# A change to a kernel

A Trainium2 kernel in raw Bass. Each change is traced through the code before it is run; then its result is given, and at the end why.

## The inputs

From the reference program:

~~~python
D_MODEL = 1024
BATCH = 1
SEQ = 128
DEPTH = 2
DEC_BATCH = 1
DEC_SEQ = 512
PAST_LEN = 128
GRID_W = 64
N_HEADS = 8
N_KV = 2
HEAD_DIM = 64
GQA = N_HEADS // N_KV
WINDOW = 128
BLOCK = 128
ATT_SCALE = HEAD_DIM ** -0.5
ROPE_BASE = 10000.0
ROPE_PAIRS = HEAD_DIM // 4
DN_HEADS = 4
DK = 128
DV = 128
DN_CONV = 5
CHUNK = 64
N_DIR = 2
ATT_Q = N_HEADS * HEAD_DIM
ATT_KV = N_KV * HEAD_DIM
DN_QK = DN_HEADS * DK
DN_V = DN_HEADS * DV
DN_CONV_CH = 2 * DN_QK + DN_V
MIX_WIDTH = ATT_Q + DN_V
IN_DIM = ATT_Q + 2 * ATT_KV + DN_CONV_CH + DN_V + 2 * N_DIR * DN_HEADS
SPLIT_POINTS = (ATT_Q, ATT_Q + ATT_KV, ATT_Q + 2 * ATT_KV, ATT_Q + 2 * ATT_KV + DN_CONV_CH,
                ATT_Q + 2 * ATT_KV + DN_CONV_CH + DN_V,
                ATT_Q + 2 * ATT_KV + DN_CONV_CH + DN_V + N_DIR * DN_HEADS)
N_EXPERTS = 16
N_GROUPS = 4
EXPERTS_PER_GROUP = N_EXPERTS // N_GROUPS
TOP_K = 2
D_FF = 512
EPS = 1e-6
kernel_name = "hybrid_swa_gdn_grouped_moe_diffusion_step"
~~~

The reference program's inputs, by name, type and shape:

~~~text
x_prompt: float32 [1, 128, 1024]
x_sample: float32 [1, 512, 1024]
cache_k: float32 [1, 2, 128, 2, 64]
cache_v: float32 [1, 2, 128, 2, 64]
state_dn: float32 [1, 2, 2, 4, 128, 128]
c: float32 [1, 1024]
c_ctx: float32 [1024]
w_ada: float32 [2, 1024, 6144]
b_ada: float32 [2, 6144]
norm_attn: float32 [2, 1024]
norm_ffn: float32 [2, 1024]
w_in: float32 [2, 1024, 2832]
conv_w: float32 [2, 5, 1536]
a_log: float32 [2, 2, 4]
dt_bias: float32 [2, 2, 4]
q_norm: float32 [2, 64]
k_norm: float32 [2, 64]
sink: float32 [2, 8]
o_norm: float32 [2, 128]
w_out: float32 [2, 1024, 1024]
router_w: float32 [1024, 16]
router_bias: float32 [16]
w_gate: float32 [2, 16, 1024, 512]
w_up: float32 [2, 16, 1024, 512]
w_down: float32 [2, 16, 512, 1024]
~~~

## The kernel

This version passes the check below. Parts that the changes do not touch are left out, as marked.

~~~python
from contextlib import ExitStack
import concourse.bass as bass
from concourse import mybir
import numpy as np
ALU = mybir.AluOpType
ACT = mybir.ActivationFunctionType
AX = mybir.AxisListType
F32 = mybir.dt.float32
I32 = mybir.dt.int32
F32R = mybir.dt.float32r
P = 128
D = 1024
KD = D // P
# ... lines 14 to 16 left out
NT = (SEQ + DEC_SEQ) // P
T = NT * P
GRID_W = 64
NH, NKV, HD = 8, 2, 64
GQA = NH // NKV
NDIR, DH, DK = 2, 4, 128
# ... lines 23 to 25 left out
ATT_Q, ATT_KV = NH * HD, NKV * HD
# ... lines 27 to 32 left out
FF = 512
KF = FF // P
# ... lines 35 to 37 left out
HB = 64
# ... lines 39 to 42 left out
ZERO = 256
BIG = 1e30
LINE = 2 + SEQ + 4 + DEC_SEQ + 2
OUTL = LINE - 4
# ... lines 47 to 71 left out
    at, cols, out = 0, {}, []
# ... lines 73 to 86 left out
class Phase:
    def __init__(self, nc, ctx, name, l=0):
        self.nc, self.ctx, self.name, self.l, self.sems, self.soft = nc, ctx, name, l, [], []
    def sb(self, name, shape, dt=F32):
        return self.ctx.enter_context(self.nc.sbuf_tensor(f"{self.name}_{name}_{self.l}", shape, dt))
    def sem(self, name):
        s = self.ctx.enter_context(self.nc.semaphore(f"{self.name}_{name}_{self.l}"))
# ... lines 94 to 105 left out
class Chain:
    def __init__(self, eng, sem):
        self.eng, self.sem, self.n = eng, sem, 0
    def link(self, ins):
        self.n += 1
        ins.then_inc(self.sem, 1)
# ... lines 112 to 116 left out
class Modulation:
    ROUNDS, COLS, STRIP = 3, 2048, 32
    def __init__(self, ph, G, A, l, slots, banks, tag):
        self.G, self.A, self.l, self.slots, self.banks = G, A, l, slots, banks
# ... lines 121 to 131 left out
        A, l = self.A, self.l
# ... lines 133 to 146 left out
    def pe_item(self, pe, n):
# ... lines 148 to 151 left out
        bank = self.banks[r % len(self.banks)]
# ... lines 153 to 169 left out
    def store(self, eng):
        eng.wait_ge(self.row_ready, self.READY)
        dst = self.A.mod_rows[self.l].rearrange("c (r j n) -> c r j n", j=4, n=512)
        for j in range(4):
            eng.dma_start(dst[:, :, j, :], self.rows[self.STRIP * j:self.STRIP * j + 2, :, :]).then_inc(self.rows_out, 16)
        eng.wait_ge(self.rows_out, 16 * 4)
def setup_phase(nc, A, G, layers):
    with ExitStack() as ctx:
        ph = Phase(nc, ctx, "setup")
# ... lines 179 to 189 left out
        def _(sp):
            sp.dma_start(crow[0:KD, :], A.c_ctx.rearrange("(k p) -> k p", p=P)).then_inc(c_in, 16)
            sp.dma_start(crow[KD:2 * KD, :], A.c.rearrange("a (k p) -> (a k) p", p=P)).then_inc(c_in, 16)
            sp.dma_start(G.c("ident"), A.consts[:, G.const_cols["ident"][0]:G.const_cols["ident"][1]]).then_inc(const_in, 16)
# ... lines 194 to 219 left out
        def _(pe):
            pe.wait_ge(const_in, 16)
            pe.wait_ge(act_c, 1)
            pe.transpose(G.ps[:, 0, 0:2 * KD], csig[:, :], G.c("ident")[0:2 * KD, 0:2 * KD]).then_inc(pe_c, 1)
# ... lines 224 to 240 left out
            dve.tensor_copy(G.eyeb[:, :], G.c("ident"))
# ... lines 242 to 245 left out
class Adaln:
    def __init__(self, ph, G, A, l, which, hT, rows, junk):
        self.ph, self.G, self.A, self.l, self.which, self.hT = ph, G, A, l, which, hT
# ... lines 249 to 261 left out
    def act_stats(self, act):
        G = self.G
        for t in range(NT):
            if t:
                act.wait_ge(self.sq, t)
            act.activation(self.junk, G.x[:, t, :], ACT.Square, accum_out=self.ss[:, t:t + 1]).then_inc(self.sq, 1)
# ... lines 268 to 271 left out
    def act_take(self, act, t):
        act.wait_ge(self.turned, 2 * t + 1)
        act.activation(self.hT[:, 0:4, t * P:(t + 1) * P], self.G.ps[:, 2 * (t % 2), :].rearrange("p (k n) -> p k n", k=4),
                       ACT.Copy).then_inc(self.act_took, 1)
    def dve_tile(self, dve, t):
        G, c, b = self.G, int(t > 0), t % self.nrow
# ... lines 278 to 294 left out
    def pe_tile(self, pe, t):
# ... lines 296 to 299 left out
        for half in range(2):
            for k in range(4):
                at = (4 * half + k) * P
                tr = pe.transpose(self.G.ps[:, 2 * (t % 2) + half, k * P:(k + 1) * P],
                                  self.rows[:, t % self.nrow, at:at + P], self.G.c("ident"))
            tr.then_inc(self.turned, 1)
def projection_phase(nc, l, A, G, M):
    QKH = NH + NKV
    NQK = 2 * DH
    with ExitStack() as ctx:
        ph = Phase(nc, ctx, "projection", l)
        hT = ph.sb("hT", [P, KD, T])
        RS, RC = 2, 2
# ... lines 313 to 315 left out
        flat = lambda a: a[:, :, :].rearrange("p a b -> p (a b)")
        ada = Adaln(ph, G, A, l, 0, hT, flat(G.z)[:, 0:2 * D].rearrange("p (a n) -> p a n", a=2), flat(cvs)[:, 0:D])
        cwr = ph.sb("cwr", [NCONV * CT, P])
        cwT = ph.sb("cwT", [P, NCONV * CT])
# ... lines 320 to 325 stand in the diff
        sq = shift[:, 0:2 * OUTL].rearrange("p (a n) -> p a n", a=2)
        sqh = shift[:, 0:2 * QKH * HD].rearrange("p (a n) -> p a n", a=2)
        rn = scale[:, 0:OUTL]
        rt = scale[:, OUTL:OUTL + 4 * QKH * PAIRS].rearrange("p (a h n) -> p a h n", a=4, h=QKH)
        QG, KVG, C0G, ABG, ZG = 0, 1, 2, 5, 6
        groups = [(Q0, 512), (ATT_Q, 256)] + [(CONV0 + 512 * n, 512) for n in range(3)] + [(AB0, 16), (Z0, 512)]
        loaded = [ph.sem(f"in_loaded{i}") for i in range(RS)]
        names = ("cw_in small_in ctx_in cw_turned cw_ready pads chan chan_taken conv_step conv_done silu_done rowp row_taken "
                 "chain head_sq head_ss head_ln head_rs k_rows prepped kv_out turn_p turn_a turn_v norm_sq_done ss_p norm_ln_done "
# ... lines 335 to 341 stand in the diff
            bank = G.ps[:, 4 + n % 4, :]
            if n < NT:
                ins = op(M.qT[:, :, n * P:(n + 1) * P], bank.rearrange("p (k n) -> p k n", k=4), **kw)
            else:
                ins = op(M.kT[:, (n - NT) * P:(n - NT + 1) * P], bank[:, 0:P], **kw)
            ins.then_inc(s_[sem], 1)
        segs = [(0, SEQ, 1), (LAT, DEC_SEQ, 0)]
        with nc.Block() as block:
            @block.sync
            def _(sp):
                src = A.w_in[l:l + 1].rearrange("a (k p) n -> p (a k) n", p=P)
                ada.load(sp)
                for g, (c0, n) in enumerate(groups):
# ... lines 355 to 359 left out
                    sp.dma_start(ring[:, g % RS, :, 0:n], src[:, :, c0:c0 + n]).then_inc(loaded[g % RS], 16)
                    if g == 1:
                        sp.dma_start(cwr[:, :], A.conv_w[l:l + 1].rearrange("a i (c p) -> (a i c) p", p=P)).then_inc(s_["cw_in"], 16)
                        sp.dma_start(gain[:, 0:NH, :], A.q_norm[l:l + 1, :].unsqueeze(1).to_broadcast([P, NH, HD])).then_inc(s_["small_in"], 16)
                        sp.dma_start(gain[:, NH:, :], A.k_norm[l:l + 1, :].unsqueeze(1).to_broadcast([P, NKV, HD])).then_inc(s_["small_in"], 16)
                        sp.dma_start(dtb[:, :], A.dt_bias[l:l + 1].rearrange("a d h -> a (d h)").to_broadcast([P, NDIR * DH])).then_inc(s_["small_in"], 16)
# ... lines 366 to 373 stand in the diff
                pool.memset(raw[:, :, :], 0.0).then_inc(s_["pads"], 1)
            @block.tensor
            def _(pe):
# ... lines 377 to 396 left out
                pe.transpose(G.ps[:, 7, 0:NCONV * CT], cwr[:, :], G.c("ident")[0:NCONV * CT, 0:NCONV * CT]).then_inc(s_["cw_turned"], 1)
# ... lines 398 to 412 left out
                for n in range(NTURN):
                    if n >= 4:
                        pe.wait_ge(s_["turn_v" if n % 2 else "turn_a"], (n - 4) // 2 + 1)
# ... lines 416 to 425 stand in the diff
                rows(ABG, range(NT))
                pe.wait_ge(s_["chan_taken"], 2 * CT)
                for t in range(NT):
# ... lines 429 to 443 left out
                for which, sem, taken in ((2, "vt_p", "v_taken"), (1, "kt_p", "k_taken")):
                    for t in range(NT):
# ... lines 446 to 449 left out
                        for h in range(DH):
                            tr = pe.transpose(G.ps[:, 2 * (which - 1) + t % 2, h * P:(h + 1) * P],
                                              G.qkvT[:, which * DH + h, tok0(t):tok0(t) + P], G.c("ident"))
                        tr.then_inc(s_[sem], 1)
            @block.scalar
            def _(act):
# ... lines 456 to 463 stand in the diff
                    act.activation(dst, src, ACT.Copy).then_inc(s_["row_taken"], 1)
                def silu(ct):
                    act.wait_ge(s_["conv_done"], ct + 1)
                    act.activation(G.qkvT[:, ct, :], cvs[:, ct % RC, :], ACT.Silu).then_inc(s_["silu_done"], 1)
                def square(ct):
                    if ct >= 2:
                        act.wait_ge(s_["ss_p"], ct - 1)
                    act.activation(sq[:, ct % 2, :], G.qkvT[:, ct, :], ACT.Square).then_inc(s_["norm_sq_done"], 1)
# ... lines 472 to 483 left out
                    take_row(r)
                act.wait_ge(s_["row_taken"], 2 * NT)
                act.wait_ge(ada.h_ready, NT)
# ... lines 487 to 493 stand in the diff
                act.activation(rs[:, :, :], rs[:, :, :], ACT.Exp, scale=-0.5).then_inc(s_["head_rs"], 1)
                act.wait_ge(s_["pads"], 1)
                for ct in range(CT):
# ... lines 497 to 499 left out
                    act.activation(raw[:, ct % RC, 2 + LAT:2 + LAT + DEC_SEQ], G.ps[:, 2 * (ct % 2), :], ACT.Copy)\
                       .then_inc(s_["chan_taken"], 1)
                    act.activation(raw[:, ct % RC, 2:2 + SEQ], G.ps[:, 2 * (ct % 2) + 1, 0:P], ACT.Copy)\
# ... lines 503 to 505 left out
                for n in range(0, NTURN, 2):
                    take_turn(act.activation, act, n, "turn_a", func=ACT.Copy)
# ... lines 508 to 515 left out
                act.activation(nb[:, :, :], G.ab[:, :, NDIR * DH:], ACT.Exp, scale=-1.0).then_inc(s_["nbexp"], 1)
# ... lines 517 to 530 left out
                for t in range(NT):
                    act.wait_ge(s_["vt_p"], t + 1)
                    act.activation(M.vrow[:, t, :], G.ps[:, 2 + t % 2, :], ACT.Copy).then_inc(s_["v_taken"], 1)
            @block.vector
            def _(dve):
                ch = Chain(dve, s_["chain"])
                def conv(ct):
# ... lines 538 to 540 left out
                    for i in range(NCONV):
                        w = cwT[:, i * CT + ct:i * CT + ct + 1]
                        src, out = raw[:, ct % RC, i:i + OUTL], cvs[:, ct % RC, :]
                        if i:
                            dve.wait_ge(s_["conv_step"], ct * (NCONV - 1) + i)
                            ins = dve.scalar_tensor_tensor(out=out, in0=src, scalar=w, in1=out, op0=ALU.mult, op1=ALU.add)
                        else:
                            ins = dve.tensor_scalar(out, src, w, None, ALU.mult)
                        ins.then_inc(s_["conv_done" if i == NCONV - 1 else "conv_step"], 1)
                def head_sums():
                    for t in range(NT):
                        dve.wait_ge(s_["head_sq"], t + 1)
# ... lines 553 to 555 left out
                    dve.tensor_scalar(ss[:, :, :], ss[:, :, :], 1.0 / HD, EPS, ALU.mult, ALU.add).then_inc(s_["head_ss"], 1)
                def head_rows(t):
# ... lines 558 to 561 left out
                    ins = dve.tensor_tensor(heads_of(t), heads_of(t), gain[:, :, :], ALU.mult)
                    if t == 0:
                        ins.then_inc(s_["k_rows"], 1)
# ... lines 565 to 569 left out
                    for ax in range(2):
# ... lines 571 to 578 left out
                        ins = dve.tensor_tensor(x1, rt[:, 2], rt[:, 3], ALU.add)
                        if ax:
                            ins.then_inc(s_["prepped"], 1)
# ... lines 582 to 612 left out
                for d in range(NDIR):
                    ch.link(dve.tensor_copy(M.beta[:, d, :, :], nb[:, :, d * DH:(d + 1) * DH]))
                    ins = dve.tensor_scalar(M.g[:, d, :, :], hi[:, :, d * DH:(d + 1) * DH], -1.0, None, ALU.mult)
                    if d:
                        ins.then_inc(s_["g_ready"], 1)
# ... lines 618 to 634 left out
def mixer_phase(nc, l, A, G, M):
    LV = len(LEVELS)
    PAIRN = NT * GQA
    PER = GQA
    assert PAIRN == PER * NT
    with ExitStack() as ctx:
        ph = Phase(nc, ctx, "mixer", l)
        E = ph.sb("decay", [P, 2, DH, P])
        Bt, BtL = ph.sb("Bt", [P, 2, DH, HB]), ph.sb("BtL", [P, DH, HB])
        QK = ph.sb("QK", [P, 2, DH, P])
        X = ph.sb("X", [P, 2, DH, HB])
        Y = ph.sb("Y", [P, 2, DH, HB])
        T1 = ph.sb("T1", [P, 2, DH, HB])
        T1L = ph.sb("T1L", [P, DH, HB])
        NTb = ph.sb("NTb", [P, 2, 2, DH, HB])
# ... lines 650 to 662 stand in the diff
        def tiles(s):
            return (0, 0) if s == 0 else (s, NT - s)
        def at(s, d):
# ... lines 666 to 671 stand in the diff
            return sum(not first_visit(a, b) for a in range(NT) for b in range(2) if (a, b) <= (s, d))
        def pair(n):
            t, j = n // GQA, n % GQA
            run = [0] if t == 0 else [x for x in (t - 1, t, t + 1) if 1 <= x < NT] + [NT]
            return t, j, run
        flat = lambda a: a.rearrange("p h n -> p (h n)")
        half = lambda b: slice(HB * b, HB * (b + 1))
        bank = lambda b: G.ps[:, b, :].rearrange("p (h n) -> p h n", h=DH)
        blocks = lambda b, c=0: G.ps[:, b, 256 * c:256 * (c + 1)].rearrange("p (h n) -> p h n", h=DH)
        with nc.Block() as block:
            @block.sync
            def _(sp):
# ... lines 684 to 686 left out
                if l == 0:
                    dst = A.y_table.rearrange("(p c) n -> p (c n)", p=P).rearrange("p (m n) -> p m n", n=ZERO)
                    sp.dma_start(dst, G.zero[:, :].unsqueeze(1).to_broadcast([P, MAXC * D // ZERO, ZERO])).then_inc(G.y_zero, 16)
# ... lines 690 to 694 left out
            def _(pool):
# ... lines 696 to 699 left out
                for s in range(NT):
                    tt, st = tiles(s), 0 if s == 0 else 1
                    for d in range(2):
                        pool.wait_ge(s_["b_done"], at(s, d))
                        masked(1, d, 1).then_inc(s_["n1_done"], 1)
                    for v in range(LV):
                        for d in range(2):
                            if v == 1:
                                pool.wait_ge(s_["y0_done"], at(s, d))
                            if v >= 2:
                                pool.wait_ge(s_["t1_p"], lev(s, v - 2, d))
                            masked(v % 2, d, LEVELS[v]).then_inc(s_["nt_done"], 1)
                    for d in range(2):
# ... lines 713 to 718 left out
                        pool.tensor_tensor(Sg[:, d], S[:, st, d], col(M.gtot[:, d, tt[d], :]), ALU.mult).then_inc(s_["sg_done"], 1)
# ... lines 720 to 726 left out
            def _(pe):
                def scores(n):
# ... lines 729 to 735 left out
                    if t:
# ... lines 737 to 740 left out
                        for kv in range(NKV):
                            for m, x in masks:
                                a = run.index(x) * P
                                mm = pe.matmul(G.ps[:, 4 + kv, a:a + P], G.eyeb[:, :], G.maskb[:, m, :], start=False,
                                               stop=((m, x) == masks[-1]))
                    mm.then_inc(s_["sc_p"], 1)
                def turn(n):
# ... lines 748 to 751 left out
                    for kv in range(NKV):
                        for i in range(len(run)):
                            tr = pe.transpose(G.ps[:, 6 + kv, i * P:(i + 1) * P], pr[:, kv, i * P:(i + 1) * P], G.c("ident"))
                    tr.then_inc(s_["pt_p"], 1)
                def values(n):
                    t, j, run = pair(n)
                    pe.wait_ge(s_["pt_taken"], n + 1)
                    if n == 0:
                        pe.wait_ge(s_["par_in"], 32)
# ... lines 761 to 767 stand in the diff
                def next_scores(n):
                    if n:
                        values(n - 1)
                    scores(n)
                def four(b, lhsT, rhs, sem):
                    for h in range(DH):
                        mm = pe.matmul(G.ps[:, b, h * P:(h + 1) * P], lhsT(h), rhs(h), start=True, stop=True)
                    mm.then_inc(s_[sem], 1)
                def eight(b, c, lhsT, rhs, sem):
                    for h in range(DH):
                        for r in range(2):
                            mm = pe.matmul(G.ps[half(r), b, 256 * c + h * HB:256 * c + (h + 1) * HB],
                                           lhsT(h)[half(r)], rhs(h)[half(r)], start=True, stop=True)
                    mm.then_inc(s_[sem], 1)
                for s in range(NT):
                    tt, st, n0 = tiles(s), 0 if s == 0 else 1, s * PER
                    kT = [lambda h, d=d: G.qkvT[:, DH + h, tok0(tt[d]):tok0(tt[d]) + P] for d in range(2)]
                    qT = [lambda h, d=d: G.qkvT[:, h, tok0(tt[d]):tok0(tt[d]) + P] for d in range(2)]
# ... lines 786 to 792 stand in the diff
                        for h in range(DH):
                            pe.matmul(G.ps[:, d, h * P:(h + 1) * P], M.g[:, d, tt[d], h:h + 1].to_broadcast([P, P]),
                                      G.c("lower" if d else "upper"), start=(h == 0), stop=False)
# ... lines 796 to 803 stand in the diff
                        pe.wait_ge(s_["y0_done"], at(s, d))
                        eight(d, 0, lambda h: Y[:, d, h, :], lambda h: G.c("eye"), "x0_p")
                    for v in range(LV):
                        for d in range(2):
                            pe.wait_ge(s_["nt_done"], lev(s, v, d))
                            if v == 0:
                                pe.wait_ge(s_["x0_done"], at(s, d))
                            else:
                                pe.wait_ge(s_["x_done"], lev(s, v - 1, d))
# ... lines 813 to 815 left out
                        if v == 3:
                            next_scores(n0 + 1)
                        for d in range(2):
                            pe.wait_ge(s_["t1_done"], lev(s, v, d))
# ... lines 820 to 826 stand in the diff
                    pe.wait_ge(s_["yf_done"], at(s, 0))
                    for h in range(DH):
                        for d in range(2):
                            mm = pe.matmul(G.ps[half(1 - d), 2, h * HB:(h + 1) * HB], BtL[half(d), h, :],
                                           X[half(d), d, h, :], start=True, stop=True)
# ... lines 832 to 836 left out
                    for d in range(2):
                        four(d, kT[d], lambda h: S[:, st, d, h, :], "ks_p")
                    pe.wait_ge(s_["t1l_done"], s + 1)
                    pe.wait_ge(s_["yf_done"], at(s, 1))
                    for h in range(DH):
                        for d in range(2):
                            mm = pe.matmul(G.ps[half(d), 3, h * HB:(h + 1) * HB], T1L[half(1 - d), h, :],
                                           YF[half(1 - d), d, h, half(1 - d)], start=True, stop=True)
# ... lines 845 to 847 left out
                    pe.wait_ge(s_["yo_done"], s + 1)
# ... lines 849 to 858 left out
                    for d in range(2):
                        pe.wait_ge(s_["w_done"], at(s, d))
                        four(d, lambda h: QK[:, d, h, :], lambda h: w[:, d, h, :], "qku_p")
# ... lines 862 to 865 left out
            def _(act):
                def exps(n):
# ... lines 868 to 870 left out
                    for kv in range(NKV):
                        ins = act.activation(pr[:, kv, 0:nk], G.ps[:, 4 + kv, 0:nk], ACT.Exp, bias=nm[:, kv:kv + 1],
                                             scale=ATT_SCALE, accum_out=rsum[:, kv:kv + 1])
                    ins.then_inc(s_["exp_done"], 1)
                def take(n):
                    nk = len(pair(n)[2]) * P
                    act.wait_ge(s_["pt_p"], n + 1)
                    act.activation(pT[:, :, 0:nk], G.ps[:, 6:8, 0:nk], ACT.Copy).then_inc(s_["pt_taken"], 1)
                for s in range(NT):
                    tt, n0 = tiles(s), s * PER
                    for d in range(2):
                        act.wait_ge(s_["r_p"], at(s, d))
                        for h in range(DH):
# ... lines 884 to 891 stand in the diff
                    for v in range(LV):
                        for d in range(2):
                            act.wait_ge(s_["t1_p"], lev(s, v, d))
                            act.activation(flat(T1[:, d]), G.ps[:, d, 0:256], ACT.Copy).then_inc(s_["t1_done"], 1)
# ... lines 896 to 901 left out
                    act.activation(flat(T1L[:, :, :]), G.ps[:, 2, 0:256], ACT.Copy, scale=-1.0).then_inc(s_["t1l_done"], 1)
                    take(n0 + 1)
                    for d in range(2):
                        act.wait_ge(s_["qs_p"], at(s, d))
                        for h in range(DH):
                            ins = act.activation(oz[:, d, h, :], G.ps[:, 2 + d, h * P:(h + 1) * P], ACT.Copy,
                                                 scale=M.ecum[:, d, tt[d], h:h + 1])
                        ins.then_inc(s_["oz_done"], 1)
                    exps(n0 + 2)
                    for d in range(2):
                        act.wait_ge(s_["u2_done"], at(s, d))
                        act.activation(flat(w[:, d]), G.ps[:, d, :], ACT.Copy).then_inc(s_["w_done"], 1)
# ... lines 914 to 917 left out
            def _(dve):
# ... lines 919 to 936 left out
                def norm(n):
# ... lines 938 to 941 left out
                    for kv in range(NKV):
                        ins = dve.tensor_scalar(pr[:, kv, 0:nk], pr[:, kv, 0:nk], rden[:, kv:kv + 1], None, ALU.mult)
                    ins.then_inc(s_["norm_done"], 1)
                for s in range(NT):
# ... lines 946 to 964 stand in the diff
                            dve.wait_ge(s_["xx_p"], lev(s, v, d))
                            if v == 0:
                                dve.wait_ge(s_["x0_done"], at(s, d))
                            else:
                                dve.wait_ge(s_["x_done"], lev(s, v - 1, d))
                            dve.tensor_tensor(X[:, d], X[:, d], blocks(d, 1), ALU.subtract).then_inc(s_["x_done"], 1)
                            dve.wait_ge(s_["yy_p"], lev(s, v, d))
                            if v:
                                dve.wait_ge(s_["y_done"], lev(s, v - 1, d, LV - 1))
                            else:
                                dve.wait_ge(s_["y0_done"], at(s, d))
                            if v < LV - 1:
                                dve.tensor_tensor(Y[:, d], Y[:, d], blocks(2 + d), ALU.subtract).then_inc(s_["y_done"], 1)
                            else:
                                if s == 0:
                                    dve.wait_ge(s_["yf_zero"], 1)
                                for b in range(2):
                                    ins = dve.tensor_tensor(YF[half(b), d, :, half(b)], Y[half(b), d], blocks(2 + d)[half(b)],
                                                            ALU.subtract)
                                ins.then_inc(s_["yf_done"], 1)
# ... lines 985 to 990 left out
                    for d in range(2):
                        ins = dve.tensor_copy(YF[half(d), d, :, half(1 - d)], blocks(3)[half(d)])
                    ins.then_inc(s_["yo_done"], 1)
# ... lines 994 to 999 left out
                    for d in range(2):
                        dve.wait_ge(s_["xz_p"], at(s, d))
                        dve.tensor_tensor(u2[:, d], bank(d), sc(M.dec, d), ALU.mult).then_inc(s_["u2_done"], 1)
                    norm(n0 + 2)
                    for d in range(2):
                        dve.wait_ge(s_["ds_p"], at(s, d))
                        dve.wait_ge(s_["sg_done"], at(s, d))
                        dve.tensor_tensor(S[:, st, d], Sg[:, d], bank(2 + d), ALU.add).then_inc(s_["st_done"], 1)
# ... lines 1008 to 1019 left out
def output_phase(nc, l, A, G, M):
    with ExitStack() as ctx:
        ph = Phase(nc, ctx, "output", l)
        KA = ATT_Q // P
# ... lines 1024 to 1033 left out
        turned, act_took, out_p, mul_done, x_done = (ph.sem(n) for n in ("turned", "act_took", "out_p", "mul_done", "x_done"))
        OB, NOB = 2, 6
        NR = 2 * NT
        with nc.Block() as block:
            @block.sync
            def _(sp):
                w = A.w_out[l:l + 1].rearrange("a k n -> (a k) n")
                for kv in range(NKV):
                    sp.dma_start(wo[kv * HD:(kv + 1) * HD, 0:KA, :],
                                 w[kv * GQA * HD:(kv + 1) * GQA * HD, :].rearrange("(j p) n -> p j n", p=HD)).then_inc(wa_in, 16)
                sp.dma_start(gain[:, :], A.o_norm[l:l + 1, :].to_broadcast([P, DK])).then_inc(par_in, 16)
                for k in range(2):
                    sp.dma_start(wo[:, KA + 2 * k:KA + 2 * k + 2, :],
                                 w[ATT_Q + 2 * k * P:ATT_Q + 2 * (k + 1) * P, :].rearrange("(k p) n -> p k n", p=P)).then_inc(wd_in, 16)
                sp.dma_start(gate[:, :, :], A.mod_rows[l][:, 2 * D:3 * D].partition_broadcast(P)).then_inc(gate_in, 16)
            @block.scalar
            def _(act):
                act.activation(sqb[:, :, :], M.o[:, :, :], ACT.Square).then_inc(sq_done, 1)
# ... lines 1052 to 1056 left out
                for t in range(NT):
                    act.wait_ge(turned, t + 1)
                    act.activation(mT[:, :, t * P:(t + 1) * P], G.ps[:, t % 2, :].rearrange("p (k n) -> p k n", k=DH),
                                   ACT.Copy).then_inc(act_took, 1)
            @block.vector
            def _(dve):
                ch = Chain(dve, chain)
                def add(r):
# ... lines 1065 to 1070 left out
                    dve.tensor_tensor(xs, xs, tmp[:, r % 2, :], ALU.add).then_inc(x_done, 1)
# ... lines 1072 to 1087 left out
            def _(pe):
                def part(r, first):
                    t, h = r // 2, r % 2
                    for k in range(KA) if first else range(KA, KD):
                        src = M.aT[:, k, :] if first else mT[:, k - KA, :]
# ... lines 1093 to 1095 left out
                def turn(t):
# ... lines 1097 to 1099 left out
                    for k in range(DH):
                        tr = pe.transpose(G.ps[:, t % 2, k * P:(k + 1) * P], M.o[:, t, k * P:(k + 1) * P], G.c("ident"))
                    tr.then_inc(turned, 1)
# ... lines 1103 to 1120 left out
        ph = Phase(nc, ctx, "router", l)
# ... lines 1122 to 1280 left out
def expert_phase(nc, l, A, G, R):
    with ExitStack() as ctx:
        ph = Phase(nc, ctx, "expert", l)
# ... lines 1284 to 1294 left out
        picked, g_p, u_p, xt_p, ht_p, y_p, half_used, w_hi_done, w_lo_done = (
# ... lines 1296 to 1312 left out
        with nc.Block() as block:
# ... lines 1314 to 1335 left out
            def _(pe):
                def turn(k, half):
                    if half == 0:
                        pe.wait_ge(gathered, k * 16 + 16)
                    for n in range(half * KD // 2, (half + 1) * KD // 2):
                        tr = pe.transpose(turned[:, n * P:(n + 1) * P], xg[:, n:D:KD], G.c("ident"))
                    if half:
                        tr.then_inc(xt_p, 1)
# ... lines 1344 to 1352 left out
                def chunk(e, k, last, final):
# ... lines 1354 to 1367 left out
                    for q in range(KF):
                        tr = pe.transpose(G.ps[:, 4, q * P:(q + 1) * P], hid[:, q:FF:KF], G.c("ident"))
                    tr.then_inc(ht_p, 1)
# ... lines 1371 to 1387 left out
            def _(act):
                def take(k):
                    act.wait_ge(xt_p, k + 2)
                    act.wait_ge(u_p, k + 1)
                    act.activation(x_hi[:, :], turned, ACT.Copy).then_inc(x_hi_done, 1)
                def split(j):
                    act.activation(w_hi[:, j, :], raw[:, j, :], ACT.Copy).then_inc(w_hi_done, 1)
# ... lines 1395 to 1398 left out
                act.activation(x_hi[:, :], turned, ACT.Copy).then_inc(x_hi_done, 1)
                for j in range(1, PIECES):
                    split(j)
                def chunk(e, k, last, final):
                    def next_hi(j):
                        if last and not final:
# ... lines 1405 to 1407 left out
                            elif j < 5:
                                act.wait_ge((g_p, u_p)[j // 2], k + (1 + j // 2))
# ... lines 1410 to 1412 left out
                    act.wait_ge(g_p, k + 1)
# ... lines 1414 to 1419 left out
                    act.activation(h_hi[:, :], G.ps[:, 4, :], ACT.Copy).then_inc(h_hi_done, 1)
# ... lines 1421 to 1425 left out
                    act.activation(y[:, 0:512], G.ps[:, 5, :], ACT.Copy).then_inc(ya, 1)
# ... lines 1427 to 1429 left out
                    dst = A.y_table.rearrange("(c p) n -> c p n", p=P)[bass.ds(k, 1)].rearrange("a p n -> p (a n)")
                    act.dma_start(dst, y[:, :]).then_inc(y_out, 16)
# ... lines 1432 to 1470 left out
def combine_phase(nc, l, A, G, R):
    with ExitStack() as ctx:
        ph = Phase(nc, ctx, "combine", l)
# ... lines 1474 to 1477 left out
        gate_in, first, both, gated, added = (ph.sem(n) for n in ("gate_in", "first", "both", "gated", "added"))
        with nc.Block() as block:
# ... lines 1480 to 1494 left out
            def _(act):
                for t in range(NT):
                    act.wait_ge(got[t % NBUF], 32 * (t // NBUF + 1))
                    act.activation(yy[:, t % NBUF, 0, :], yy[:, t % NBUF, 0, :], ACT.Copy, scale=R.gates[:, 0, t:t + 1]).then_inc(first, 1)
# ... lines 1499 to 1511 left out
def store_phase(nc, A, G):
    with ExitStack() as ctx:
        out = ctx.enter_context(nc.semaphore("x_out"))
# ... lines 1515 to 1522 left out
def build(nc, A, const_cols, n_const, layers=DEPTH):
    with ExitStack() as top:
        def sb(name, shape, dt=F32, ctx=top):
            return ctx.enter_context(nc.sbuf_tensor(name, shape, dt))
        G = Names()
        G.ps = top.enter_context(nc.psum_tensor("ps", [P, 8, 512], F32))
        G.const = sb("consts_sb", [P, n_const])
        G.c = lambda name: G.const[:, const_cols[name][0]:const_cols[name][1]]
        G.x = sb("x_sb", [P, NT, D])
        G.eps, G.lnq = sb("eps", [P, 1]), sb("lnq", [P, 1])
        G.zero = sb("zero", [P, ZERO])
        G.eyeb, G.maskb = sb("eye_bf", [P, P], BF16), sb("mask_bf", [P, 2, P], BF16)
        G.y_zero = top.enter_context(nc.semaphore("y_zero"))
        G.condT = sb("condT", [P, KD, Modulation.STRIP])
        G.const_cols = const_cols
        G.soft = {n: top.enter_context(nc.semaphore(n)) for n in
                  ("table_out", "scattered", "gathered", "y_got0", "y_got1", "y_got2")}
        A.mod_rows = [nc.dram_tensor(f"mod_rows{l}", [2, 6 * D], F32, kind="Internal").ap() for l in range(layers)]
        A.idx_table = nc.dram_tensor("idx_table", [MAXC * P, 1], I32, kind="Internal").ap()
        A.h_table = nc.dram_tensor("h_table", [T, D], F32, kind="Internal").ap()
        A.y_table = nc.dram_tensor("y_table", [MAXC * P, D], F32, kind="Internal").ap()
        setup_phase(nc, A, G, SETUP_LAYERS)
# ... lines 1545 to 1551 stand in the diff
                M.g, M.beta, M.cum, M.gtot, M.dec, M.ecum, M.bias = (
                    sb(f"dn_{n}_{l}", [P, NDIR, NT, DH], ctx=mixer) for n in ("g", "beta", "cum", "gtot", "dec", "ecum", "bias"))
                M.krow = sb(f"krow_{l}", [P, NT, DH * DK], ctx=mixer)
                M.vrow = sb(f"vrow_{l}", [P, NT, DH * DK], ctx=mixer)
                M.qT = sb(f"qT_{l}", [P, GQA, T], ctx=mixer)
                M.kT = sb(f"kT_{l}", [P, T + PAST], ctx=mixer)
                projection_phase(nc, l, A, G, M)
                M.aT = sb(f"attT_{l}", [P, GQA, T], ctx=mixer)
                M.o = sb(f"o_{l}", [P, NT, DNV], ctx=mixer)
                mixer_phase(nc, l, A, G, M)
                output_phase(nc, l, A, G, M)
            with ExitStack() as moe:
                R = Names()
                R.slots = sb(f"slots_{l}", [P, 2, NT], I32, ctx=moe)
                R.gates = sb(f"gates_{l}", [P, 2, NT], ctx=moe)
                R.chunks = sb(f"chunks_{l}", [P, NE], I32, ctx=moe)
                R.base = sb(f"chunk_base_{l}", [P, NE + 1], I32, ctx=moe)
                R.last = sb(f"last_chunk_{l}", [P, NE], I32, ctx=moe)
                R.idx = sb(f"slot_tokens_{l}", [P, MAXC], I32, ctx=moe)
                R.raw = sb(f"expert_raw_{l}", [P, PIECES, PIECE], ctx=moe)
# ... lines 1572 to 1594 left out
    A = Names()
    (A.x_prompt, A.x_sample, A.cache_k, A.cache_v, A.state_dn, A.c, A.c_ctx, A.w_ada, A.b_ada, A.norm_attn, A.norm_ffn,
     A.w_in, A.conv_w, A.a_log, A.dt_bias, A.q_norm, A.k_norm, A.sink, A.o_norm, A.w_out, A.router_w, A.router_bias,
     A.w_gate, A.w_up, A.w_down) = [args[name] for name in _INS]
    A.consts = args["consts"]
    A.y_prompt, A.y_sample, A.new_k, A.new_v, A.new_state = [args[name] for name, _ in _OUTS]
# ... lines 1601 to 1603 left out
~~~

## The check

Each version is built for the chip and then run in the instruction-level simulator with its race detector on. The run must end, and the outputs must be finite and agree with the reference within bounds. A version can fail by a data race, a semaphore race, a deadlock, NaN or inf, wrong values, a read of memory that it has not written, or a refusal by the build. The simulator fills memory that was never written with NaN and refuses most reads of bytes that still belong to an earlier tile. The race detector takes semaphore waits and drains, with what follows from them, as order. Queue order serves between TensorE's matmuls and transposes, except in the row-tile case below; on another engine it does not order a compute instruction's write after an earlier compute instruction's read, whatever the distance. It also counts as data races, when nothing orders them, two engines on one PSUM bank and 32-partition quadrant, reads included; two matmuls from different row tiles of one tiling mode into one bank and quadrant; and two Pool instructions in which different Q7 cores both read or both write the same 16 partitions, the cores being counted from each operand's start partition. A wait on an engine's compute instruction covers its earlier compute instructions. Most reads of SBUF or PSUM bytes last written under another tensor's name are refused, padding included.

## Change 1, to the kernel above

~~~diff
--- before.py
+++ after.py
@@ -320,6 +320,7 @@
         gain = ph.sb("qk_gain", [P, QKH, HD])
         ss, rs = ph.sb("qk_ss", [P, NT, QKH]), ph.sb("qk_rs", [P, NT, QKH])
         kctx = ph.sb("kctx", [P, ATT_KV])
+        qk = ph.sb("qk_rows", [P, NT, QKH * HD])
         dtb, alog = ph.sb("dt_bias", [P, NDIR * DH]), ph.sb("a_log", [P, NDIR * DH])
         xa, lo, hi, nb, lnb = (ph.sb(n, [P, NT, NDIR * DH]) for n in ("xa", "lo", "hi", "nb", "lnb"))
         shift, scale = flat(ada.shift), flat(ada.scale)
@@ -335,7 +336,7 @@
                  "rn_done normed x_ready e1 l1 ea nbexp lnb g_ready gc_p gc_read exps kt_p vt_p k_taken v_taken").split()
         s_ = {n: ph.sem(n) for n in names}
         def heads_of(t):
-            return G.qkv[:, t, 0:QKH * HD].rearrange("p (h d) -> p h d", d=HD)
+            return qk[:, t, 0:QKH * HD].rearrange("p (h d) -> p h d", d=HD)
         NTURN = 2 * NT + 1
         def take_turn(op, eng, n, sem, **kw):
             eng.wait_ge(s_["turn_p"], n + 1)
@@ -366,8 +367,8 @@
                         sp.dma_start(alog[:, :], A.a_log[l:l + 1].rearrange("a d h -> a (d h)").to_broadcast([P, NDIR * DH])).then_inc(s_["small_in"], 16)
                         sp.dma_start(kctx[:, :], A.cache_k[0, l:l + 1].rearrange("a s k d -> (a s) (k d)")).then_inc(s_["ctx_in"], 16)
                 sp.wait_ge(s_["k_rows"], 1)
-                sp.dma_start(A.new_k[0, l:l + 1].rearrange("a s k d -> (a s) (k d)"), G.qkv[:, 0, ATT_Q:ATT_Q + ATT_KV]).then_inc(s_["kv_out"], 16)
-                sp.dma_start(A.new_v[0, l:l + 1].rearrange("a s k d -> (a s) (k d)"), G.qkv[:, 0, ATT_Q + ATT_KV:]).then_inc(s_["kv_out"], 16)
+                sp.dma_start(A.new_k[0, l:l + 1].rearrange("a s k d -> (a s) (k d)"), qk[:, 0, ATT_Q:]).then_inc(s_["kv_out"], 16)
+                sp.dma_start(A.new_v[0, l:l + 1].rearrange("a s k d -> (a s) (k d)"), G.v[:, 0, :]).then_inc(s_["kv_out"], 16)
                 sp.wait_ge(s_["kv_out"], 32)
             @block.gpsimd
             def _(pool):
@@ -416,10 +417,10 @@
                     bank = G.ps[:, 4 + n % 4, :]
                     if n < NT:
                         for k in range(GQA):
-                            tr = pe.transpose(bank[:, k * P:(k + 1) * P], G.qkv[:, n, 2 * k * HD:2 * (k + 1) * HD], G.c("ident"))
+                            tr = pe.transpose(bank[:, k * P:(k + 1) * P], qk[:, n, 2 * k * HD:2 * (k + 1) * HD], G.c("ident"))
                     else:
                         u = n - NT
-                        tr = pe.transpose(bank[:, 0:P], kctx[:, :] if u == NT else G.qkv[:, u, ATT_Q:ATT_Q + ATT_KV], G.c("ident"))
+                        tr = pe.transpose(bank[:, 0:P], kctx[:, :] if u == NT else qk[:, u, ATT_Q:], G.c("ident"))
                     tr.then_inc(s_["turn_p"], 1)
                 pe.wait_ge(s_["turn_a"], (NTURN + 1) // 2)
                 pe.wait_ge(s_["turn_v"], NTURN // 2)
@@ -456,8 +457,11 @@
                 def take_row(r):
                     g, t = r // NT, r % NT
                     act.wait_ge(s_["rowp"], r + 1)
-                    dst = [G.qkv[:, t, 0:ATT_Q], G.qkv[:, t, ATT_Q:], G.ab[:, t, :], G.z[:, t, :]][g]
+                    dst = [qk[:, t, 0:ATT_Q], G.v[:, t, :], G.ab[:, t, :], G.z[:, t, :]][g]
                     src = G.ps[:, 4 + r % 4, 0:dst.shape[1]]
+                    if g == 1:
+                        act.activation(qk[:, t, ATT_Q:], src, ACT.Copy)
+                        src = G.ps[:, 4 + r % 4, ATT_KV:2 * ATT_KV]
                     if g == 0:
                         dst = dst.rearrange("p (j g d) -> p g j d", g=NKV, j=GQA)
                         src = src.rearrange("p (g j d) -> p g j d", g=NKV, j=GQA)
@@ -487,7 +491,7 @@
                 for t in range(NT):
                     if t >= 2:
                         act.wait_ge(s_["head_ss"], t - 1)
-                    act.activation(sqh[:, t % 2, :], G.qkv[:, t, 0:QKH * HD], ACT.Square).then_inc(s_["head_sq"], 1)
+                    act.activation(sqh[:, t % 2, :], qk[:, t, 0:QKH * HD], ACT.Square).then_inc(s_["head_sq"], 1)
                 act.wait_ge(s_["head_ss"], NT + 1)
                 act.activation(rs[:, :, :], ss[:, :, :], ACT.Ln).then_inc(s_["head_ln"], 1)
                 act.wait_ge(s_["head_ln"], 1)
@@ -650,13 +654,14 @@
         YF = ph.sb("YF", [P, 2, DH, P])
         z, u2, w, oz, Sg = (ph.sb(n, [P, 2, DH, P]) for n in ("z", "u2", "w", "oz", "Sg"))
         S = ph.sb("S", [P, 2, NDIR, DH, P])
+        kept = ph.sb("gram", [P, NT - 1, 2, DH, P])
         sinks, nsinks = ph.sb("sink", [P, NH]), ph.sb("nsink", [P, NH])
         sink, nsink = (a[:, :].rearrange("p (g j) -> p j g", g=NKV) for a in (sinks, nsinks))
         vctx = ph.sb("vctx", [P, ATT_KV])
         pr, pT = ph.sb("probs", [P, NKV, 512]), ph.sb("probsT", [P, NKV, 512])
         mx, nm, sx, es, rsum, rden = (ph.sb(n, [P, NKV]) for n in ("mx", "nm", "sx", "es", "rsum", "rden"))
         names = ("chain par_in s_in s_zero yf_zero s_out r_p g_p kq_p x0_p t1_p xx_p yy_p t1l_p yl_p ks_p xz_p qs_p qku_p ds_p "
-                 "e_done b_done bl_done n1_done nt_done y0_done qk_done x0_done t1_done x_done y_done yf_done t1l_done yo_done "
+                 "gram_kept kq_kept e_done b_done bl_done n1_done nt_done y0_done qk_done x0_done t1_done x_done y_done yf_done t1l_done yo_done "
                  "z_done u2_done w_done oz_done o2_done sg_done st_done o_done "
                  "sc_p stats exp_done norm_done pt_p pt_taken pv_p out_done").split()
         s_ = {n: ph.sem(n) for n in names}
@@ -666,6 +671,10 @@
             return 2 * s + d + 1
         def lev(s, v, d, n=LV):
             return 2 * (n * s + v) + d + 1
+        def made(s, d):
+            return 1 if s == 0 else 2 * min(s, 2) + d
+        def in_psum(s):
+            return s <= NT // 2
         def first_visit(s, d):
             return d == 0 if s == 0 else s < NT - s
         def second_visits(s, d):
@@ -761,7 +770,7 @@
                     for i, x in enumerate(run):
                         for kv in range(NKV):
                             v = (vctx[:, half(kv)] if x == NT else
-                                 G.qkv[:, x, ATT_Q + ATT_KV + kv * HD:ATT_Q + ATT_KV + (kv + 1) * HD])
+                                 G.v[:, x, half(kv)])
                             mm = pe.matmul(G.ps[half(kv), 6, 0:P], v, pT[:, kv, i * P:(i + 1) * P],
                                            start=(i == 0), stop=(i == len(run) - 1))
                     mm.then_inc(s_["pv_p"], 1)
@@ -786,7 +795,8 @@
                     for d in range(2):
                         if s:
                             pe.wait_ge(s_["st_done"], at(s - 1, d))
-                        four(2 + d, kT[d], kT[d], "g_p")
+                        if in_psum(s) and (s or not d):
+                            four(2 + d, kT[d], kT[d], "g_p")
                     for d in range(2):
                         if s:
                             pe.wait_ge(s_["o_done"], at(s - 1, d))
@@ -796,8 +806,11 @@
                         pe.matmul(G.ps[:, d, :], G.eyeb[:, :], row(G.maskb[:, d, :], DH), start=False, stop=True).then_inc(s_["r_p"], 1)
                     if s:
                         turn(n0 - 1)
-                    for d in range(2):
+                    if s == 0:
+                        four(3, kT[0], qT[0], "kq_p")
+                    for d in range(2) if s and in_psum(s) else ():
                         pe.wait_ge(s_["bl_done"], at(s, d))
+                        pe.wait_ge(s_["gram_kept"], made(s, d) - 1)
                         four(2 + d, kT[d], qT[d], "kq_p")
                     next_scores(n0)
                     for d in range(2):
@@ -820,7 +833,9 @@
                             if v:
                                 pe.wait_ge(s_["y_done"], lev(s, v - 1, d, LV - 1))
                             else:
-                                pe.wait_ge(s_["qk_done"], at(s, d))
+                                pe.wait_ge(s_["qk_done"], at(s, 1 if s == 0 else d))
+                                if s and in_psum(s):
+                                    pe.wait_ge(s_["kq_kept"], made(s, d) - 1)
                             eight(d, 1, lambda h: Y[:, d, h, :], lambda h: T1[:, d, h, :], "xx_p")
                             eight(2 + d, 0, lambda h: T1[:, d, h, :], lambda h: Y[:, d, h, :], "yy_p")
                     pe.wait_ge(s_["x_done"], lev(s, LV - 1, 1))
@@ -884,8 +899,14 @@
                             ins = act.activation(E[:, d, h, :], G.ps[:, d, h * P:(h + 1) * P], ACT.Exp,
                                                  bias=M.bias[:, d, tt[d], h:h + 1])
                         ins.then_inc(s_["e_done"], 1)
+                    for d in range(2) if s and in_psum(s) else ():
+                        act.wait_ge(s_["g_p"], made(s, d))
+                        act.activation(flat(kept[:, tt[d] - 1, 0]), G.ps[:, 2 + d, :], ACT.Copy).then_inc(s_["gram_kept"], 1)
                     if s:
                         take(n0 - 1)
+                    for d in range(2) if s and in_psum(s) else ():
+                        act.wait_ge(s_["kq_p"], made(s, d))
+                        act.activation(flat(kept[:, tt[d] - 1, 1]), G.ps[:, 2 + d, :], ACT.Copy).then_inc(s_["kq_kept"], 1)
                     for d in range(2):
                         act.wait_ge(s_["x0_p"], at(s, d))
                         act.activation(flat(X[:, d]), G.ps[:, d, 0:256], ACT.Copy).then_inc(s_["x0_done"], 1)
@@ -946,19 +967,29 @@
                     tt, st, n0 = tiles(s), 0 if s == 0 else 1, s * PER
                     sc = lambda a, d: col(a[:, d, tt[d], :])
                     for d in range(2):
-                        dve.wait_ge(s_["g_p"], at(s, d))
+                        if in_psum(s):
+                            dve.wait_ge(s_["g_p"], made(s, d))
+                            gram = bank(2 if s == 0 else 2 + d)
+                        else:
+                            dve.wait_ge(s_["gram_kept"], made(2, 1) - 1)
+                            gram = kept[:, tt[d] - 1, 0]
                         dve.wait_ge(s_["e_done"], at(s, d))
                         for b in range(2):
-                            ins = dve.tensor_tensor(Bt[half(b), d], bank(2 + d)[half(b), :, half(b)], E[half(b), d, :, half(b)], ALU.mult)
+                            ins = dve.tensor_tensor(Bt[half(b), d], gram[half(b), :, half(b)], E[half(b), d, :, half(b)], ALU.mult)
                         ins.then_inc(s_["b_done"], 1)
-                        dve.tensor_tensor(BtL[half(d)], bank(2 + d)[half(d), :, half(1 - d)], E[half(d), d, :, half(1 - d)],
+                        dve.tensor_tensor(BtL[half(d)], gram[half(d), :, half(1 - d)], E[half(d), d, :, half(1 - d)],
                                           ALU.mult).then_inc(s_["bl_done"], 1)
                     for d in range(2):
                         dve.wait_ge(s_["n1_done"], at(s, d))
                         dve.tensor_tensor(Y[:, d], NTb[:, 1, d], row(G.c("eye"), DH), ALU.add).then_inc(s_["y0_done"], 1)
                     for d in range(2):
-                        dve.wait_ge(s_["kq_p"], at(s, d))
-                        dve.tensor_tensor(QK[:, d], bank(2 + d), E[:, d], ALU.mult).then_inc(s_["qk_done"], 1)
+                        if in_psum(s):
+                            dve.wait_ge(s_["kq_p"], made(s, d))
+                            kq = bank(3 if s == 0 else 2 + d)
+                        else:
+                            dve.wait_ge(s_["kq_kept"], made(2, 1) - 1)
+                            kq = kept[:, tt[d] - 1, 1]
+                        dve.tensor_tensor(QK[:, d], kq, E[:, d], ALU.mult).then_inc(s_["qk_done"], 1)
                     stats(n0)
                     for v in range(LV):
                         for d in range(2):
@@ -1545,7 +1576,7 @@
         for l in range(layers):
             with ExitStack() as mixer:
                 G.qkvT = sb(f"qkvT_{l}", [P, CT, OUTL], ctx=mixer)
-                G.qkv = sb(f"qkv_{l}", [P, NT, ATT_Q + 2 * ATT_KV], ctx=mixer)
+                G.v = sb(f"v_{l}", [P, NT, ATT_KV], ctx=mixer)
                 G.z = sb(f"z_{l}", [P, NT, DNV], ctx=mixer)
                 G.ab = sb(f"ab_{l}", [P, NT, 2 * NDIR * DH], ctx=mixer)
                 M = Names()
~~~

### Trace

1. The hunks, in order.
- `qk` [P, 5, 640] is new in the projection phase; `heads_of`, the `new_k` DMA, the turn transposes and the `sqh` Square move from `G.qkv` to `qk`.
- The `new_v` DMA and `values` read `G.v`.
- `take_row`: for g == 1 an added copy into `qk[:, t, ATT_Q:]`, then a copy into `G.v`.
- Mixer: `kept` [P, 4, 2, 4, 128], semaphores `gram_kept` and `kq_kept`, helpers `made` and `in_psum`.
- PE: the `g_p` and `kq_p` matmuls run only for s ≤ 2; at s = 0 gram goes to bank 2 and kq to bank 3; new waits on `gram_kept`, `kq_kept`, and a changed `qk_done` wait.
- ACT: copies of banks 2 + d into `kept` at s = 1, 2.
- DVE: gram and kq come from PSUM for s ≤ 2, from `kept` for s = 3, 4.
- Build: `G.qkv` [P, 5, 768] becomes `G.v` [P, 5, 128].

2. Shapes in `take_row`. NT = (128 + 512) / 128 = 5, QKH·HD = 640, ATT_KV = 128. For g = 1, `dst` is `G.v[:, t, :]`, width 128, so `src` is columns 0:128, the keys, copied to `qk[:, t, 512:640]`. Then `src` becomes columns 128:256, the values, into `G.v`. The group `(ATT_Q, 256)` fills exactly these 256 columns. The added copy has no increment, but `row_taken` fires on the later copy and a wait on it covers the earlier instruction. `act.wait_ge(s_["row_taken"], 2 * NT)` stands before the Square reads all 640 columns, so the split is ordered.

3. `G.v[:, x, half(kv)]` is columns 64·kv to 64·kv + 64, the same values as the old slice at offset 640 + 64·kv. The `new_v` DMA waits on `k_rows` ≥ 1, raised by the DVE's `head_rows(0)`; its waits are in left-out lines, and `head_ss` follows `head_sq`, which follows the `row_taken` wait. `G.v` is written under its own name in the projection phase before the mixer reads it.

4. Space. Projection: `qk` adds 5·640·4 = 12,800 B, and `G.qkv` to `G.v` frees 15,360 − 2,560 = 12,800 B; net zero. Mixer: `kept` is 4·2·4·128·4 = 16,384 B, net +3,584 B. The total cannot be formed from the printed lines.

5. Counts. `tiles`: s = 1 (1, 4), s = 2 (2, 3), s = 3 (3, 2), s = 4 (4, 1). `in_psum` holds for s ≤ 2. `g_p` increments: one at s = 0 (value 1), two at s = 1 (2, 3), two at s = 2 (4, 5). `made` gives 1; 2, 3; 4, 5. These agree, and `kq_p` runs the same way. `gram_kept` reaches 1, 2 at s = 1 and 3, 4 at s = 2, equal to `made(s, d) - 1`; `made(2, 1) - 1` = 4 is the final value, so every such wait can be met.

6. Contents of `kept`. Index `tt[d] - 1`: s = 1 writes 0 and 3, s = 2 writes 1 and 2; s = 3 reads 2 and 1, s = 4 reads 3 and 0. Each product depends only on the tile, so the reuse is the right data, and the waits for 4 put all writes before the reads.

7. Does s = 0 hold? PE writes bank 2 (gram) and bank 3 (kq) once; ACT's new loops are empty there, and the DVE reads both banks for both directions. The `yy_p` matmul for d = 0 overwrites bank 2: it waits `qk_done` ≥ at(0, 1) = 2, a DVE instruction later than all four `Bt`/`BtL` reads. The d = 1 matmul into bank 3 waits for the same value, which is the last read of kq. That changed wait closes both banks.

8. Who reads bank 2 at s = 1? PE raises `g_p` to 2 after `four(2, kT[0], kT[0], "g_p")`. ACT's queue: `act.wait_ge(s_["r_p"], 3)`, four Exps, `e_done` = 3; the same for d = 1, `e_done` = 4; then `act.wait_ge(s_["g_p"], 2)` and `act.activation(flat(kept[:, 0, 0]), G.ps[:, 2, :], ACT.Copy)`, all 128 partitions of bank 2. DVE's queue: `dve.wait_ge(s_["g_p"], 2)`, `dve.wait_ge(s_["e_done"], 3)`, then `tensor_tensor(Bt[half(b), 0], gram[half(b), :, half(b)], ...)` for b = 0, 1 and the `BtL` product, all reading bank 2 on partitions 0:64 and 64:128.

9. Is either reader ordered after the other? The DVE's wait `e_done` ≥ 3 covers ACT's instructions up to the d = 0 Exps; the copy into `kept` comes later in ACT's queue and is not covered. The DVE waits on `gram_kept` only in the `else` branch, s ≥ 3. ACT's waits before the copy are `r_p` ≥ 4 and `g_p` ≥ 2; the PE waits printed before those matmuls are `st_done` and `o_done` of step s − 1, which say nothing of `b_done` or `bl_done` at s = 1. `bl_done` is waited on by PE only afterwards, ahead of the `kq_p` matmul. The Trainium skill, page "PSUM — Partial Sum Buffer", states that a ScalarE read with a VectorE read on one bank and quadrant raises a collision, whether or not the columns are the same, and the check counts that pair as a data race. Nothing printed orders these two reads of bank 2.

10. Bank 3 at s = 1. The DVE waits `g_p` ≥ 3 and `e_done` ≥ 4; ACT waits `g_p` ≥ 3 directly after the bank 2 copy. Both are released by nearly the same event, so the reads of bank 3 are likely to overlap in time as well.

11. The kq copies. After `kq_p` ≥ 2, the DVE runs `tensor_tensor(QK[:, 0], kq, E[:, 0])` on bank 2, and ACT, after `take(n0 - 1)`, copies `G.ps[:, 2, :]` into `kept[:, 0, 1]`. PE waits on both `qk_done` and `kq_kept` before overwriting, which protects the write, yet neither reader waits on the other. The same unordered pair recurs for bank 3 and at s = 2.

12. Removed waits at s = 3, 4. PE drops the `bl_done` wait, which guarded only the removed `kq_p` matmuls; `BtL` is read after `yf_done`, a later DVE instruction. `st_done` of s − 1 is still waited on before banks 2 and 3 are written by `yy_p`. No cycle appears: ACT's copies need only `g_p`, raised earlier in PE's queue, and `take(n0 - 1)` needs `turn(n0 - 1)`, issued before PE's `gram_kept` wait.

13. Weighing. The projection hunks, counts and indices are sound. The first fault met is in layer 0's mixer at s = 1, d = 0: ACT's copy of bank 2 into `kept` against the DVE's `Bt`/`BtL` reads of the same bank and quadrants, unordered on every schedule since no semaphore links them. A build refusal for the extra 3,584 B would come earlier but cannot be shown. The forecast is a data race reported as a PSUM bank conflict.

Verdict before the run: it fails with a data race (chance of passing: 4 in 100).

### Result

The version failed with a data race.

~~~text
PsumBankConflict: PSUM bank conflict (core 0): DVE READ(ps) and the earlier Activation READ(ps) both use PSUM bank 2, partitions 0-31, and nothing orders them: the earlier instruction is Activation instruction #199 and engine DVE is only synchronized with Activation instructions through #194.
Prior Instruction I-4152 : ACT Activation wait:S[mixer_g_p_0]>=2 out=[dt.float32@mixer_gram_0_set:[[4096, 128], [1, 512]]] in=[dt.float32@ps_set+1024:[[4096, 128], [1, 512]], 0, 1, 0] func=ActivationFunctionType.Copy  update:S[mixer_gram_kept_0]++1
Current Instruction I-4629 : DVE TensorTensor wait:S[mixer_e_done_0]>=3 out=[dt.float32@mixer_Bt_0_set:[[512, 64], [1, 256]]] in=[dt.float32@ps_set+1024:[[4096, 64], [128, 4], [1, 64]], dt.float32@mixer_decay_0_set:[[1024, 64], [128, 4], [1, 64]]] op=AluOpType.mult 
~~~

## Trying a fix

Step 9 found it: Activation #199 is the `gram_kept` copy released by `g_p` >= 2; the DVE's `Bt` product waits `e_done` >= 3, synchronized only through #194. Bank 2 needs the copy after `bl_done`; step 11's kq pair needs the same after `qk_done`.

~~~diff
--- before.py
+++ after.py
@@ -902,4 +902,5 @@
                     for d in range(2) if s and in_psum(s) else ():
                         act.wait_ge(s_["g_p"], made(s, d))
+                        act.wait_ge(s_["bl_done"], at(s, d))
                         act.activation(flat(kept[:, tt[d] - 1, 0]), G.ps[:, 2 + d, :], ACT.Copy).then_inc(s_["gram_kept"], 1)
                     if s:
@@ -907,4 +908,5 @@
                     for d in range(2) if s and in_psum(s) else ():
                         act.wait_ge(s_["kq_p"], made(s, d))
+                        act.wait_ge(s_["qk_done"], at(s, d))
                         act.activation(flat(kept[:, tt[d] - 1, 1]), G.ps[:, 2 + d, :], ACT.Copy).then_inc(s_["kq_kept"], 1)
                     for d in range(2):
~~~

At s = 1 and 2 each copy now follows the DVE's last read of its bank; `gram_kept` and `kq_kept` still hold back PE's next write. No cycle appears: `bl_done` needs only `g_p` and `e_done`, both raised earlier, and `qk_done` needs the gram copies, `kq_p` and the Pool's `n1_done`, none after the kq copy. Counts and space are unchanged. The remaining risk is a fault in s = 3 or 4, or in left-out lines, that the first one hid. Chance of passing: 88 in 100.

The patched version passed the check.

The run confirms the two added waits under this check; the patched version was not run on a chip. It cures the fault and gives up the overlap of each copy with the DVE's reads of the same product. "`bl_done` needs only `g_p` and `e_done`" is false: it also needs the DVE's earlier queue, partly left out. Each copy follows the last read of its product, not "of its bank". The `qk_done` hunk was not tested alone.

## Why change 1 failed

Before the change the DVE was the only printed reader of the gram and kq products, so no order between readers was needed. The rule that decides is the check's: two engines on one PSUM bank and quadrant need order, reads included. The Trainium skill, "PSUM — Partial Sum Buffer", reports status 1004 and mostly wrong read data, so a chip is harmed whenever the two reads overlap (not run).

The trace in hindsight. Steps 8 and 9 decided it: they named the pair that the message reports.

Step 7's "all four `Bt`/`BtL` reads" is false. Each direction has two `Bt` products and one `BtL`, six in all. `qk_done` ≥ 2 still covers them.

Step 12's "ACT's copies need only `g_p`" is false of the kq copies, which wait on `kq_p`. PE raises `kq_p` before it waits on `kq_kept`, so this makes no cycle.

Step 3 rested on left-out waits of `head_rows(0)`. Step 10's overlap in time was a guess, not run.

The space doubt of steps 4 and 13 is settled: the build accepted the extra 3,584 B. The bank 3 pair (step 10) and the kq pairs (step 11) were not reported. The patched version orders both, since its waits stand in loops over both directions at s = 1 and 2.

To carry over. When a change adds an access by a second engine to a PSUM bank and quadrant that another engine already uses, check that semaphores order one access after the other, even where both only read or the columns differ. A reader may instead take an SBUF copy, once it has waited for that copy. Both waiting on the matmul's semaphore, and TensorE waiting on both before it overwrites, leaves the two reads unordered.
